# A change to a kernel

A Trainium2 kernel in raw Bass for eight cores. Each change is traced through the code before it is run; then its result is given, and at the end why.

## The inputs

From the reference program:

~~~python
D_MODEL = 1024
BATCH = 1
SEQ = 2048
DEPTH = 2
CHUNK = 64
Q_BLOCK = 128
N_A_LAYERS = DEPTH // 2
N_B_LAYERS = DEPTH - N_A_LAYERS
A_HEADS = 8
A_NOPE = 128
A_ROPE = 64
A_VDIM = 128
A_QK = A_NOPE + A_ROPE
A_Q_LORA = 384
A_KV_LORA = 256
A_WIDTH = A_HEADS * A_VDIM
A_IN = A_Q_LORA + A_KV_LORA + A_ROPE + A_WIDTH
ROPE_THETA = 10000.0
B_Q_HEADS = 16
B_KV_HEADS = 2
B_GROUP = B_Q_HEADS // B_KV_HEADS
B_HEAD_DIM = 64
B_WIDTH = B_Q_HEADS * B_HEAD_DIM
B_KV_WIDTH = B_KV_HEADS * B_HEAD_DIM
WINDOW = 128
WIN_CHUNKS = WINDOW // CHUNK
NUM_BUCKETS = 32
MAX_DISTANCE = 128
DEEPNORM_ALPHA = (2 * DEPTH) ** 0.25
DEEPNORM_BETA = (8 * DEPTH) ** -0.25
NORM_EPS = 1e-5
MASK_VALUE = -1e30
kernel_name = "yoco_mla_swa_sink_deepnorm"
_drawn_inputs = setup_inputs
def setup_inputs(seed: int = 0) -> dict:
    key = jax.random.key(seed)
    ks = jax.random.split(key, 14)
    f32 = jnp.float32
    nrm = lambda k, shape, scale: jax.random.normal(k, shape, f32) * scale
    return {
        "x": nrm(ks[0], (BATCH, SEQ, D_MODEL), 1.0),
        "w_in_a": nrm(ks[1], (N_A_LAYERS, D_MODEL, A_IN), D_MODEL ** -0.5),
        "q_norm_a": 1.0 + nrm(ks[2], (N_A_LAYERS, A_Q_LORA), 0.02),
        "kv_norm_a": 1.0 + nrm(ks[3], (N_A_LAYERS, A_KV_LORA), 0.02),
        "w_uq_a": nrm(ks[4], (N_A_LAYERS, A_Q_LORA, A_HEADS * A_QK), A_Q_LORA ** -0.5),
        "w_ukv_a": nrm(ks[5], (N_A_LAYERS, A_KV_LORA, A_HEADS * (A_NOPE + A_VDIM)), A_KV_LORA ** -0.5),
        "w_o_a": nrm(ks[6], (N_A_LAYERS, A_WIDTH, D_MODEL), A_WIDTH ** -0.5 * DEEPNORM_BETA),
        "w_kv_shared": nrm(ks[7], (D_MODEL, 2 * B_KV_WIDTH), D_MODEL ** -0.5),
        "w_in_b": nrm(ks[8], (N_B_LAYERS, D_MODEL, 2 * B_WIDTH), D_MODEL ** -0.5),
        "sinks_b": nrm(ks[9], (N_B_LAYERS, B_Q_HEADS), 0.5),
        "w_o_b": nrm(ks[10], (N_B_LAYERS, B_WIDTH, D_MODEL), B_WIDTH ** -0.5 * DEEPNORM_BETA),
        "rel_bias_table": nrm(ks[11], (NUM_BUCKETS, B_Q_HEADS), 0.2),
        "ln_gain": 1.0 + nrm(ks[12], (DEPTH, D_MODEL), 0.02),
        "ln_bias": nrm(ks[13], (DEPTH, D_MODEL), 0.02),
    }
def setup_inputs(seed=0):
    import zlib
    import numpy as np
    out = dict(_drawn_inputs(seed))
    spreads = {}
    factors = {'w_in_a': 2.914,
     'q_norm_a': 8.0,
     'kv_norm_a': 8.0,
     'w_uq_a': 3.316,
     'w_ukv_a': 2.898,
     'w_o_a': 2.892,
     'sinks_b': 38.97,
     'rel_bias_table': 8.0}
    for name, (base, spread) in spreads.items():
        noise = np.random.default_rng([zlib.crc32(name.encode()), seed]).standard_normal(out[name].shape)
        drawn = base * np.exp(spread * noise) if base else spread * noise
        out[name] = __import__('jax').numpy.asarray(drawn.astype(out[name].dtype))
    for name, factor in factors.items():
        out[name] = (out[name] * factor).astype(out[name].dtype)
    return out
~~~

## The kernel

This version passes the check below. Parts that the changes do not touch are left out, as marked.

~~~python
import math
import numpy as np
import concourse.bass as bass
from concourse import mybir
F32 = mybir.dt.float32
F32R = mybir.dt.float32r
ALU = mybir.AluOpType
ACT = mybir.ActivationFunctionType
AX = mybir.AxisListType
P = 128
D = 1024
S = 2048
NCORES = 8
KD = D // P
CH = 512
# ... lines 16 to 20 left out
Q_LORA, KV_LORA, ROPE, NOPE, VD, HA = 384, 256, 64, 128, 128, 8
QT, KT = Q_LORA // P, KV_LORA // P
HALF = ROPE // 2
GATE0 = Q_LORA + KV_LORA + ROPE
SCALE = float(NOPE + ROPE) ** -0.5
OWN = S // NCORES
BLOCKS = OWN // P + 1
NQ = BLOCKS * P
FIRST = S // P - BLOCKS
# ... lines 30 to 32 left out
HB, BD, GROUPS, BUCKETS = 16, 64, 2, 32
BAND = 2 * P
LINE = 3 * P
PAIRS = HB // 2
LEAD = KD
XR = 12
OR = 3
NOWN = QT + KD
# ... lines 41 to 46 stand in the diff
    if count > 0:
        eng.wait_ge(sem, count)
def product(nc, out, wh, wl, ah, al, first, last):
    nc.tensor.matmul(out, wh, ah, start=first, stop=False)
    nc.tensor.matmul(out, wh, al, start=False, stop=False)
    return nc.tensor.matmul(out, wl, ah, start=False, stop=last)
def attention_steps():
# ... lines 54 to 61 left out
    def behind(h, i, work):
# ... lines 63 to 70 left out
        for n in range(max(len(work), len(softmax))):
            last = softmax[n // every:n // every + 1] if (n + 1) % every == 0 else []
# ... lines 73 to 89 left out
def build(nc, x_t, x_rows_in, w_kv_a, w_own, gains, key_turn_in, key_table_in, key_mask_in, query_mask_in, w_u, w_up, w_ring, w_kv,
# ... lines 91 to 93 left out
    def at(name, where, shape, dt=F32):
        return nc.alloc_sbuf_tensor_at(name, shape, dt, offset=BASE + int(where * KB))
# ... lines 96 to 119 left out
    small = lambda name, n, shape: at(name, 220 + n / 32, shape)
# ... lines 121 to 146 left out
    w_raw, w_lo = ([at(f"w_{x}{s}", a, [P, D], dt) for s, (a, _) in enumerate(ring)] for x, dt in (("raw", F32), ("lo", F32R)))
    w_hi = [at(f"w_hi{s}", a, [P, D], F32R) for s, (_, a) in enumerate(ring)]
    g_hi, g_lo = (at(f"gated_{x}", a, [P, HA, NQ], F32R) for x, a in (("hi", 158), ("lo", 170)))
    kvw_raw, kvw_lo = (at(x, 137, [P, 2, KD, P], dt) for x, dt in (("kvw_raw", F32), ("kvw_lo", F32R)))
    kvw_hi = at("kvw_hi", 64, [P, 2, KD, P], F32R)
    x_own = at("x_own", 72, [P, BLOCKS, D])
# ... lines 153 to 160 stand in the diff
    affine_a = at("affine_a", 206, [P, 2, D])
    sink = at("sink", 214, [P, HB])
    swa_query_mask = at("swa_query_mask", 215, [P, OWN])
    one_hot = at("one_hot", 216, [BUCKETS, LINE])
    rel_tab = at("rel_tab", 217.5, [BUCKETS, HB])
# ... lines 166 to 178 stand in the diff
    sems = lambda name, n: [sem(f"{name}{i}") for i in range(n)]
    WP = KD
    wkv_loaded, wkv_hi_done, wkv_split = sems("wkv_loaded", WP), sem("wkv_hi_done"), sem("wkv_split")
    x_loaded, x_hi_done, x_split, x_used = sems("x_loaded", XR), sem("x_hi_done"), sem("x_split"), sem("x_used")
    own_loaded, own_hi_done, own_split, own_done = sems("own_loaded", OR), sem("own_hi_done"), sem("own_split"), sem("own_done")
    own_read = sem("own_read")
    consts_in, gain_in, table_in, consts_set = sem("consts_in"), sem("gain_in"), sem("table_in"), sem("consts_set")
    mask_in, mask_done, key_mask_done = sem("mask_in"), sem("mask_done"), sem("key_mask_done")
    kv_read, sq_done, sq_split, ssq_done = sem("kv_read"), sem("sq_done"), sem("sq_split"), sem("ssq_done")
    sq_added, sq_hi_done = sem("sq_added"), sem("sq_hi_done")
# ... lines 189 to 191 left out
    rms_done, rinv_k, c_done, c_hi, ckv_split = sem("rms_done"), sem("rinv_k"), sem("c_done"), sem("c_hi"), sem("ckv_split")
    rms_q_done, rinv_q, cq_done, cq_hi_done, cq_split = (
        sem(x) for x in ("rms_q_done", "rinv_q", "cq_done", "cq_hi_done", "cq_split"))
    rk_low, rk_parts, rk_sum, rk_hi, kr_split = (sem(x) for x in ("rk_low", "rk_parts", "rk_sum", "rk_hi", "kr_split"))
# ... lines 196 to 206 left out
    LATE_BLOCK = HA * BLOCKS - 2
# ... lines 208 to 210 left out
    u_loaded, up_loaded, u_hi_done, up_hi_done, u_split, up_split = (
        sem(x) for x in ("u_loaded", "up_loaded", "u_hi_done", "up_hi_done", "u_split", "up_split"))
    work_done, work_hi, work_free = sem("work_done"), sem("work_hi"), sem("work_free")
    score_done, max_done, top_done, neg_done = sem("score_done"), sem("max_done"), sem("top_done"), sem("neg_done")
    exp_done, sum_done, rinv_done, norm_done = sem("exp_done"), sem("sum_done"), sem("rinv_done"), sem("norm_done")
    rq_parts, rq_sum, rq_hi, rq_split = sem("rq_parts"), sem("rq_sum"), sem("rq_hi"), sem("rq_split")
    pv_done, gated_done, zeroed = sem("pv_done"), sem("gated_done"), sem("zeroed")
    w_loaded, w_hi_done, w_split, w_used = sems("w_loaded", WR), sem("w_hi_done"), sem("w_split"), sem("w_used")
    def w_ready(eng, m):
        eng.wait_ge(w_split, m + 1)
    HIGH_FILL = [("w", 1, 0), ("w", 1, 1), ("w", 2, 0), ("w", 2, 1), ("g", 0), ("w", 3, 0), ("w", 3, 1), ("g", 1), ("w", 4, 0),
                 ("w", 4, 1), ("g", 2), ("g", 3), ("g", 4), ("g", 5)]
    LOW_FILL = [(), (), ("w", 1, 0), ("w", 1, 1), ("w", 2, 0), ("w", 2, 1), ("g", 0), ("w", 3, 0), ("w", 3, 1), ("g", 1),
# ... lines 224 to 230 stand in the diff
    x_own_in, affine_in, affine_b_in, tail_in = sems("x_own_in", BLOCKS), sem("affine_in"), sem("affine_b_in"), sem("tail_in")
    half_done, half_added = sem("half_done"), sem("half_added")
    stat_done, mean_done, std_done, rstd_done = sem("stat_done"), sem("mean_done"), sem("std_done"), sem("rstd_done")
    centred, row_done, pool_row_scaled, pool_row_done, out_stored = (
        sem(x) for x in ("centred", "row_done", "pool_row_scaled", "pool_row_done", "out_stored"))
    x_turned, x_turn_hi, x_turn_split = sem("x_turned"), sem("x_turn_hi"), sem("x_turn_split")
    kv_done, k_hi_done, k_done, v_copied, v_turned, v_hi_done, v_done = (
        sem(x) for x in ("kv_done", "k_hi_done", "k_done", "v_copied", "v_turned", "v_hi_done", "v_done"))
    tile_done, gate_b_done, qb_hi_done, qb_split, qmask_done = (
# ... lines 240 to 246 stand in the diff
    last_exp = score_no(HA - 1, BLOCKS - 1, NCH - 1) + 1
    all_pv = HA * KBS
    with nc.Block() as block:
        @block.sync
        def _(sp):
            def load_x(j):
                need(sp, x_used, j - XR + 1)
                sp.dma_start(x_raw[:, j % XR, :], x_t[j]).then_inc(x_loaded[j % XR], 16)
            def load_own(o):
                need(sp, own_done, o - OR + 1)
                sp.dma_start(own_raw[:, o % OR, :, :], w_own[o]).then_inc(own_loaded[o % OR], 16)
            for p in range(WP):
                k = slice(p, p + 1)
# ... lines 260 to 293 left out
            def load_w(m):
                before = m - WR
# ... lines 296 to 321 left out
            for seq, t in enumerate(ORDER):
                sp.dma_start(x_own[:, seq, :], x_rows_in[t]).then_inc(x_own_in[seq], 16)
                if seq == 0:
                    for n, src in enumerate((ln_gain[0], ln_bias[0])):
                        sp.dma_start(affine_a[:, n, :], src.partition_broadcast(P)).then_inc(affine_in, 16)
            sp.wait_ge(g_split, HA)
            sp.dma_start(swa_key_mask[BD:, :], swa_key_mask_in).then_inc(tail_in, 16)
            for n, src in enumerate((ln_gain[1], ln_bias[1])):
                sp.dma_start(affine_b[:, n, :], src.partition_broadcast(P)).then_inc(affine_b_in, 16)
            bands = bass.AP(tensor=line.tensor, offset=P - 1, ap=[[LINE - 1, P], [P * LINE, HB], [1, BAND]])
            def load_bias(n):
                need(sp, swa_max, 4 * (n - 1))
                sp.dma_start(bias[:, n % 2, :, :], bands[:, 2 * n:2 * n + 2, :]).then_inc(bias_in[n % 2], 16)
            for m in range(WR, 2 * KD):
                load_w(m)
            sp.wait_ge(half_done, 2 * BLOCKS)
# ... lines 338 to 347 stand in the diff
                sp.wait_ge(row_done, BLOCKS + n + 1)
                cols = slice(n * CH, (n + 1) * CH)
                sp.dma_start(out[P:, cols], y_rows[:, 2, cols]).then_inc(out_stored, 16)
            sp.wait_ge(out_stored, 48)
        @block.gpsimd
        def _(pool):
# ... lines 354 to 357 left out
            def rotate_key(c):
# ... lines 359 to 362 left out
                pool.tensor_tensor(both, both, key_turn[:, c, :], ALU.mult).then_inc(rk_parts, 1)
# ... lines 364 to 366 left out
            def key_low(c):
                keys = slice(c * CH, (c + 1) * CH)
# ... lines 369 to 391 left out
            def rotate_queries(p):
# ... lines 393 to 399 left out
                for n in range(4):
                    to, from_ = (slice(x * HALF, (x + 1) * HALF) for x in (n, n ^ 1))
                    pool.tensor_tensor(swapped[to], raw[from_], sin[from_], ALU.mult).then_inc(rq_parts, 1)
                    pool.wait_ge(rq_parts, 5 * p + n + 1)
                pool.tensor_tensor(rotated, raw, cos, ALU.mult).then_inc(rq_parts, 1)
                pool.wait_ge(rq_parts, 5 * p + 5)
                pool.tensor_tensor(rotated, rotated, swapped, ALU.add).then_inc(rq_sum, 1)
# ... lines 407 to 410 left out
            for h in range(HA):
                if h + 1 < HA:
                    split_u(h + 1)
                for i in range(BLOCKS):
                    normalise(h, i)
                    if i == 0 and h % 2 == 1 and h + 1 < HA:
# ... lines 417 to 436 stand in the diff
            pool.wait_ge(centred, BLOCKS + 1)
            y = y_rows[:, 1, :]
            pool.tensor_scalar(y, y, rstd[:, BLOCKS % 2, 1:2], 1.0, ALU.mult, ALU.mult).then_inc(pool_row_scaled, 1)
            pool.wait_ge(pool_row_scaled, 1)
            pool.tensor_tensor(y, y, affine_b[:, 1, :], ALU.add).then_inc(pool_row_done, 1)
        @block.tensor
        def _(pe):
# ... lines 444 to 454 left out
            for c in range(NCH):
                need(pe, kv_read, c - 1)
                need(pe, c_done, (c - 1) * KT)
                for k in range(KD):
# ... lines 459 to 461 left out
                    for n in range(KT):
                        cols = slice(n * P, (n + 1) * P)
# ... lines 464 to 467 left out
                    last = nc.tensor.matmul(o, w_rope[:, k, :], x_lo[:, j % XR, :], start=False, stop=k == KD - 1)
# ... lines 469 to 472 left out
            for o in range(NOWN):
# ... lines 474 to 477 left out
                else:
                    before = max(p for p in range(o) if own_bank(p) is own_bank(o))
# ... lines 480 to 483 left out
                for k in range(KD):
                    s = ((NCH - 1) * KD + k) % XR
                    last = product(nc, own_bank(o)[:, 0:NQ], own_hi[:, o % OR, k, :], own_lo[:, o % OR, k, :],
# ... lines 487 to 498 left out
            for st in STEPS:
                if st[0] == "QN" or st[0] == "QR":
# ... lines 501 to 509 left out
                    for j in range(QT):
                        cols = slice(c0 + j * P, c0 + (j + 1) * P)
                        last = product(nc, out_[:, 0:NQ], hi[:, cols], lo[:, cols], cq_hi[:, j, :], cq_lo[:, j, :],
# ... lines 513 to 525 left out
                elif st[0] == "V":
# ... lines 527 to 529 left out
                    for half in range(2):
                        keys = slice((2 * jj + half) * P, (2 * jj + half + 1) * P)
                        o = out_[:, half * 2 * VD:(half + 1) * 2 * VD]
                        for j in range(KT):
                            cols = slice(j * 2 * VD, (j + 1) * 2 * VD)
                            last = product(nc, o, ckv_hi[:, j, keys], ckv_lo[:, j, keys], up_hi[:, cols], up_lo[:, cols],
                                           j == 0, j == KT - 1)
                    last.then_inc(work_done, 1)
                elif st[0] == "S":
# ... lines 539 to 553 left out
                    keys, rows = slice(kb * CH, kb * CH + width(i, kb)), slice(i * P, (i + 1) * P)
# ... lines 555 to 560 left out
                elif st[0] == "T":
# ... lines 562 to 567 left out
                    for i in range(i0, BLOCKS):
                        last = nc.tensor.transpose(out_[:, i * P:(i + 1) * P],
# ... lines 570 to 590 left out
            def turn_rows(seq, t):
                pe.wait_ge(row_done, seq + 1)
                for b in range(2):
                    need(pe, x_turn_split, 2 * seq + b - 1)
                    for j in range(4):
                        k = b * 4 + j
                        last = nc.tensor.transpose(bank[4 + b][:, j * P:(j + 1) * P], y_rows[:, t, k * P:(k + 1) * P], ident[:, :])
                    last.then_inc(x_turned, 1)
            rows = lambda t: slice(t * P, (t + 1) * P)
            for seq, t in enumerate(ORDER):
                if seq == 0:
                    pe.wait_ge(exp_done, last_exp)
                need(pe, half_added, 2 * (seq - 1))
                s = 2 * (seq % 2)
                for k in range(KD):
# ... lines 606 to 608 left out
                    for n in range(2):
                        cols = slice(n * CH, (n + 1) * CH)
                        last = product(nc, bank[s + n][:, :], g_hi[:, k, rows(t)], g_lo[:, k, rows(t)],
                                       w_hi[slot(k)][:, cols], w_lo[slot(k)][:, cols], k == 0, k == KD - 1)
                        if k == KD - 1:
                            last.then_inc(half_done, 1)
                    if seq == BLOCKS - 1 and k < KD - 1:
                        last.then_inc(w_used, 1)
                    if seq == BLOCKS - 1 and k == 5:
# ... lines 618 to 642 stand in the diff
                                       k == 0, k == KD - 1)
                    last.then_inc(kv_done, 1)
            def turn_values():
                pe.wait_ge(v_copied, 1)
# ... lines 647 to 660 stand in the diff
                if n == 0:
                    pe.wait_ge(k_done, GROUPS)
                    pe.wait_ge(half_added, 2 * BLOCKS)
                    pe.wait_ge(qmask_done, 4)
                need(pe, swa_max, 4 * n)
                for a in range(2):
# ... lines 667 to 674 stand in the diff
                for b in range(2):
                    need(pe, swa_turn_split, 2 * (n - 1) + b + 1)
                    if n == 0:
                        pe.wait_ge(x_turn_split, 6)
                    for j in range(4):
                        key, row, a = TILES[4 * b + j]
                        at_ = (key - row) * P
                        last = nc.tensor.transpose(bank[4 + b][:, j * P:(j + 1) * P], prob_b[:, n % 2, 2 * a + row, at_:at_ + P],
                                                   ident[:, :])
                    last.then_inc(swa_turned, 1)
            def swa_values(n):
                kv = n // (PAIRS // GROUPS)
                pe.wait_ge(swa_turn_split, 2 * n + 2)
                if n == 0:
                    pe.wait_ge(v_done, 1)
                    pe.wait_ge(k_done, GROUPS)
                need(pe, swa_gated, 2 * (n - 1))
                out_ = bank[6 + n % 2]
                for key, t0, t1, o0 in ((1, 2, 6, 0), (0, 0, 2, 0), (2, 6, 8, 2 * P)):
                    hi, lo = (x[:, n % 2, t0:t1, :].rearrange("p a n -> p (a n)") for x in (ptb_hi, ptb_lo))
                    o = out_[:, o0:o0 + (t1 - t0) * P]
                    for x, (a, b) in enumerate(((vs_hi, hi), (vs_hi, lo), (vs_lo, hi))):
                        last = nc.tensor.matmul(o, a[:, key, kv, :], b, start=key == 1 and x == 0, stop=key == 2 and x == 2,
                                                skip_group_check=True)
                last.then_inc(swa_pv, 1)
            def output_b(t, n, k0, k1):
                for k in range(k0, k1):
# ... lines 702 to 704 left out
                    cols = slice(n * CH, (n + 1) * CH)
                    last = product(nc, bank[2 * (1 - t) + n][:, :], gb_hi[:, k, rows(t)], gb_lo[:, k, rows(t)],
                                   w_hi[slot(m)][:, cols], w_lo[slot(m)][:, cols], k == 0, k == KD - 1)
                if k1 == KD:
                    last.then_inc(half_done, 1)
            for n in range(PAIRS + 5):
# ... lines 711 to 718 stand in the diff
                    output_b(0, 1, 0, 3)
                    output_b(0, 0, 2, 3)
                elif n == PAIRS + 2:
                    output_b(0, 0, 3, 4)
                    output_b(0, 1, 3, 4)
                    pe.wait_ge(swa_max, 4 * PAIRS)
                    output_b(1, 0, 0, 3)
                elif n == PAIRS + 3:
# ... lines 727 to 745 left out
        def _(act):
            copy = lambda out_, in_: nc.scalar.activation(out_, in_, ACT.Copy)
# ... lines 748 to 763 left out
            def key_swap(c):
                act.wait_ge(kv_read, c + 1)
                for n in range(2):
                    to = slice(ROPE + n * HALF, ROPE + (n + 1) * HALF)
# ... lines 768 to 772 left out
            def key_high(c):
                keys = slice(c * CH, (c + 1) * CH)
# ... lines 775 to 783 left out
            def kv_high(c):
                keys = slice(c * CH, (c + 1) * CH)
# ... lines 786 to 861 left out
            def w_high(m):
                act.wait_ge(w_loaded[slot(m)], 16 * (m // WR + 1))
                copy(w_hi[slot(m)][:, :], w_raw[slot(m)][:, :]).then_inc(w_hi_done, 1)
            def w_high_half(m, half):
# ... lines 866 to 868 left out
                cols = slice(half * CH, (half + 1) * CH)
                last = copy(w_hi[slot(m)][:, cols], w_raw[slot(m)][:, cols])
# ... lines 871 to 876 left out
            for st in STEPS:
# ... lines 878 to 899 left out
                elif st[0] == "E":
# ... lines 901 to 905 left out
                    nc.scalar.activation(prob_of(b, kb * CH, kb * CH + width(i, kb)), bank[kb][:, 0:width(i, kb)], ACT.Exp,
                                         bias=nmax[:, b % 2:b % 2 + 1], scale=SCALE,
# ... lines 908 to 925 left out
            def root(row):
                act.wait_ge(mean_done, row + 1)
                nc.scalar.activation(rstd[:, row % 2, 0:1], mv[:, 1:2], ACT.Sqrt, bias=eps[:, 0:1], scale=1.0).then_inc(std_done, 1)
            def turn_high(seq, t):
                for b in range(2):
                    act.wait_ge(x_turned, 2 * seq + b + 1)
                    copy(xt_hi[:, b * 4:(b + 1) * 4, t * P:(t + 1) * P],
                         bank[4 + b][:, :].rearrange("p (a n) -> p a n", a=4)).then_inc(x_turn_hi, 1)
            root(0)
            act.wait_ge(kvw_loaded, 16)
            copy(kvw_hi[:, :, :, :], kvw_raw[:, :, :, :]).then_inc(kvw_hi_done, 1)
            w_high(KD)
            turn_high(0, ORDER[0])
            root(1)
            for m in range(KD + 1, KD + 4):
                w_high(m)
            turn_high(1, ORDER[1])
# ... lines 943 to 1001 stand in the diff
                    need(act, swa_pv, n - 1)
                    copy(ptb_hi[:, n % 2, 4 * b:4 * b + 4, :].rearrange("p a n -> p (a n)"), bank[4 + b][:, :]).then_inc(swa_turn_hi, 1)
            def gated_high(n):
# ... lines 1005 to 1011 stand in the diff
                if n - 6 in LATE:
# ... lines 1013 to 1024 stand in the diff
        @block.vector
        def _(dve):
            tt = nc.vector.tensor_tensor
            def low(dst, src, hi):
                return tt(dst, src, r(hi), ALU.subtract)
            def wkv_low(p):
                k = slice(p, p + 1)
                dve.wait_ge(wkv_hi_done, 2 * p + 2)
                low(w_rope[:, k, ROPE:], wkv_raw[:, k, LAT:], w_rope[:, k, 0:ROPE]).then_inc(wkv_split, 1)
                low(wkv_lo[:, k, 0:LAT], wkv_raw[:, k, 0:LAT], wkv_hi[:, k, :]).then_inc(wkv_split, 1)
            def x_low(j):
                dve.wait_ge(x_hi_done, j + 1)
                low(x_lo[:, j % XR, :], x_raw[:, j % XR, :], x_hi[:, j % XR, :]).then_inc(x_split, 1)
            def own_low(o):
                dve.wait_ge(own_hi_done, o + 1)
                low(own_lo[:, o % OR, :, :], own_raw[:, o % OR, :, :], own_hi[:, o % OR, :, :]).then_inc(own_split, 1)
# ... lines 1041 to 1065 left out
            def kv_low(c):
                keys = slice(c * CH, (c + 1) * CH)
# ... lines 1068 to 1115 left out
            def w_low(m):
                dve.wait_ge(w_hi_done, m + 1)
                low(w_lo[slot(m)][:, :], w_raw[slot(m)][:, :], w_hi[slot(m)][:, :]).then_inc(w_split, 1)
# ... lines 1119 to 1190 left out
            def add_half(row, t, x, bank0, n):
                y, cols = y_rows[:, t, :], slice(n * CH, (n + 1) * CH)
# ... lines 1193 to 1219 left out
            def turn_low(seq, t):
                for b in range(2):
                    dve.wait_ge(x_turn_hi, 2 * seq + b + 1)
                    to = (slice(None), slice(b * 4, (b + 1) * 4), slice(t * P, (t + 1) * P))
                    low(xt_lo[to], bank[4 + b][:, :].rearrange("p (a n) -> p a n", a=4), xt_hi[to]).then_inc(x_turn_split, 1)
            dve.wait_ge(affine_in, 32)
            for seq, t in enumerate(ORDER):
                dve.wait_ge(x_own_in[seq], 16)
                layer_norm(seq, t, x_own[:, seq, :], 2 * (seq % 2), affine_a)
                if seq == 0:
                    w_low(KD)
                if seq == 1:
                    w_low(KD + 1)
                if seq < 2:
                    turn_low(seq, t)
                if seq == 1:
                    w_low(KD + 2)
                    w_low(KD + 3)
                    dve.wait_ge(kvw_hi_done, 1)
                    low(kvw_lo[:, :, :, :], kvw_raw[:, :, :, :], kvw_hi[:, :, :, :]).then_inc(kvw_split, 1)
# ... lines 1240 to 1263 stand in the diff
                    dve.wait_ge(tail_in, 64)
                for u in range(4):
# ... lines 1266 to 1282 stand in the diff
                    hi, lo = (x[:, n % 2, 4 * b:4 * b + 4, :].rearrange("p a n -> p (a n)") for x in (ptb_hi, ptb_lo))
# ... lines 1284 to 1289 stand in the diff
                    g = gate_b[part, n, :].rearrange("p (b n) -> p b n", b=2)
                    tt(g, src, g, ALU.mult).then_inc(swa_gated, 1)
# ... lines 1292 to 1298 stand in the diff
                if 6 <= n < PAIRS + 3:
                    gating(n - 6)
                if 4 <= n < PAIRS + 4:
                    swa_turn_low(n - 4)
                if n - 6 in LATE:
                    gated_low(n - 6)
                if 1 <= n <= PAIRS:
# ... lines 1306 to 1313 stand in the diff
            dve.wait_ge(affine_b_in, 32)
            first, second = BLOCKS, BLOCKS + 1
            for n in range(2):
                add_half(first, 1, y_rows[:, 1, :], 2, n)
            centre(first, 1, affine_b)
# ... lines 1319 to 1323 left out
            for n in range(2):
                scaled(second, 2, affine_b, slice(n * CH, (n + 1) * CH))
def rope_constants():
    power = -np.arange(HALF, dtype=np.float32) / np.float32(HALF)
    inv = (10000.0 ** power.astype(np.float64)).astype(np.float32)
    angle = inv[:, None] * np.arange(S, dtype=np.float32)[None, :]
    c, s = np.cos(angle), np.sin(angle)
# ... lines 1331 to 1360 left out
def tiles(w):
    return w.reshape(KD, P, -1, P).transpose(2, 1, 0, 3)
def kernel(**inputs):
    import concourse.bacc as bacc
    from concourse.bass_utils import run_bass_kernel_spmd
    nc = bacc.Bacc("TRN2", target_bir_lowering=False, num_devices=1, dynamic_dma_scratch_size=1024)
    a = {k: np.asarray(v) for k, v in inputs.items()}
    x, w_in = a["x"][0], a["w_in_a"][0]
    uq = a["w_uq_a"][0].reshape(QT, P, HA, NOPE + ROPE).transpose(2, 1, 0, 3)
    uqr = uq[..., NOPE:].reshape(HA // 2, 2, P, QT, ROPE).transpose(0, 2, 3, 1, 4).reshape(HA // 2, P, -1)
# ... lines 1371 to 1378 stand in the diff
        "gains": np.concatenate([a["kv_norm_a"][0], a["q_norm_a"][0]]).reshape(KT + QT, P).T,
        "w_u": np.concatenate([uq[..., :NOPE].reshape(HA, P, -1), ukv[..., :NOPE].reshape(HA, P, -1)], -1),
        "w_up": np.concatenate([uv, uqr], -1), "w_ring": w_ring,
        "w_kv": tiles(a["w_kv_shared"]).transpose(1, 0, 2, 3), "ln_gain": a["ln_gain"], "ln_bias": a["ln_bias"],
        "sinks": a["sinks_b"][0], "rel_table": a["rel_bias_table"], "onehot": bucket_constants(),
        "ident": np.eye(P, dtype=np.float32),
    }
    same = {k: np.ascontiguousarray(v) for k, v in same.items()}
    table = rope_constants()
    turn = np.concatenate([table[:, 0], table[HALF:, 1], table[:HALF, 1]])
    maps = []
    for core in range(NCORES):
        shift = S - (core + 1) * OWN
        rotated = np.roll(x, shift, axis=0)
        km, qm, ks, qs = mask_constants(core)
        own = {
            "x_t": rotated.reshape(NCH, CH, KD, P).transpose(0, 2, 3, 1).reshape(NCH * KD, P, CH),
# ... lines 1396 to 1406 left out
~~~

## The check

Each version is built for the chip and then run in the instruction-level simulator with its race detector on. The run must end, and the outputs must be finite and agree with the reference within bounds. A version can fail by a data race, a semaphore race, a deadlock, NaN or inf, wrong values, a read of memory that it has not written, or a refusal by the build. The simulator fills memory that was never written with NaN and refuses most reads of bytes that still belong to an earlier tile.

## Change 1, to the kernel above

~~~diff
--- before.py
+++ after.py
@@ -41,6 +41,9 @@
 WARM = 10
 WR = 9
 NW = 4 * KD
+TILE_ORDER = [("g", 0), ("g", 1), ("g", 2), ("g", 3), ("q", 0), ("q", 1), ("q", 2), ("g", 4), ("q", 3), ("g", 5), ("q", 4), ("g", 6),
+              ("q", 5), ("q", 6), ("g", 7), ("q", 7)]
+FILLS = {2: 4, 3: 5, 4: 6, 6: 7}
 def r(ap):
     return ap.bitcast(F32)
 def need(eng, sem, count):
@@ -153,8 +156,8 @@
     y_rows = at("y_rows", 84, [P, BLOCKS, D])
     affine_b = at("affine_b", 96, [P, 2, D])
     xt_hi, xt_lo = (at(f"xt_{x}", a, [P, KD, NQ], F32R) for x, a in (("hi", 104), ("lo", 116)))
-    k_st = at("k_st", 128, [P, GROUPS, NQ], F32R)
-    k_hm = at("k_hm", 131, [P, GROUPS, NQ], F32R)
+    k_hh = at("k_hh", 128, [P, GROUPS, NQ], F32R)
+    k_lm = at("k_lm", 131, [P, GROUPS, NQ], F32R)
     vs_hi, vs_lo = (at(f"vs_{x}", a, [P, BLOCKS, GROUPS, P], F32R) for x, a in (("hi", 146), ("lo", 149)))
     v_turn = at("v_turn", 152, [P, NQ])
     swa_key_mask = at("swa_key_mask", 153.5, [P, NQ])
@@ -166,13 +169,11 @@
     line_sb = at("line_sb", 218, [HB, LINE])
     gate_b = at("gate_b", 72, [P, PAIRS, OWN])
     gb_hi, gb_lo = (at(f"gated_b_{x}", a, [P, PAIRS, OWN], F32R) for x, a in (("hi", 137), ("lo", 174)))
-    prob_b = at("prob_b", 64, [P, 2, 4, BAND])
+    prob_b = at("prob_b", 182, [P, 2, 4, BAND + 2])
     bias = at("bias", 158, [P, 2, 2, BAND])
     ptb_hi, ptb_lo = (at(f"ptb_{x}", a, [P, 2, 8, P], F32R) for x, a in (("hi", 162), ("lo", 206)))
-    qb_hh = at("qb_hh", 80, [P, 2, 2, OWN], F32R)
-    qb_lm = at("qb_lm", 170, [P, 2, 2, OWN], F32R)
-    mxb, nmaxb, sumb, rinvb, esink, den = (small(x, 12 + n, [P, 2, 4]) for n, x in
-                                          enumerate(("mxb", "nmaxb", "sumb", "rinvb", "esink", "den")))
+    qb = [at(f"qb{s}", a, [P, 2, 2, OWN], F32R) for s, a in enumerate((80, 170))]
+    mxb, nmaxb, sumb, rinvb = (small(x, 12 + n, [P, 2, 4]) for n, x in enumerate(("mxb", "nmaxb", "sumb", "rinvb")))
     bank = [nc.alloc_psum_tensor(f"bank{i}", [P, CH], F32) for i in range(8)]
     line = nc.dram_tensor("bias_line", [HB, P, LINE], F32).ap()
     sem = lambda name: nc.alloc_semaphore(name)
@@ -224,7 +225,9 @@
                 ("w", 4, 0), ("w", 4, 1), ("g", 2), ("g", 3), ("g", 4), ("g", 5)]
     EARLY = 5
     LATE = range(PAIRS - 3, PAIRS)
-    tile_bank = lambda n: bank[(2, 3, 6, 7)[n] if n < 4 else 2 + n % 2]
+    place = {t: i for i, t in enumerate(TILE_ORDER)}
+    def tile_out(i):
+        return bank[6 + i if i < 2 else 2 + i % 2][:, 0:OWN]
     slot = lambda m: (m + 8) % WR
     g_hi_done, g_split = sem("g_hi_done"), sem("g_split")
     kvw_loaded, kvw_hi_done, kvw_split = sem("kvw_loaded"), sem("kvw_hi_done"), sem("kvw_split")
@@ -240,7 +243,7 @@
         sem(x) for x in ("tile_done", "gate_b_done", "qb_hi_done", "qb_split", "qmask_done"))
     line_made, line_copied, line_stored, bias_in = sem("line_made"), sem("line_copied"), sem("line_stored"), sems("bias_in", 2)
     swa_scored, swa_max, swa_neg, swa_exp, swa_sink = (sem(x) for x in ("swa_scored", "swa_max", "swa_neg", "swa_exp", "swa_sink"))
-    swa_den, swa_rinv, swa_norm = sem("swa_den"), sem("swa_rinv"), sem("swa_norm")
+    gates_done, swa_rinv, swa_norm = sem("gates_done"), sem("swa_rinv"), sem("swa_norm")
     swa_turned, swa_turn_hi, swa_turn_split = sem("swa_turned"), sem("swa_turn_hi"), sem("swa_turn_split")
     swa_pv, swa_gated, gb_hi_done, gb_split = sem("swa_pv"), sem("swa_gated"), sem("gb_hi_done"), sem("gb_split")
     ORDER = (1, 2, 0)
@@ -338,10 +341,11 @@
             sp.wait_ge(line_stored, 16)
             load_bias(0)
             load_bias(1)
+            BIAS_BEHIND = {23: (2,), 26: (3,), 28: (4,), 29: (5,), 31: (6, 7)}
             for m in range(2 * KD, NW):
                 load_w(m)
-                if m >= 3 * KD + 2:
-                    load_bias(m - 3 * KD)
+                for n in BIAS_BEHIND.get(m, ()):
+                    load_bias(n)
             sp.wait_ge(pool_row_done, 1)
             sp.dma_start(out[0:P, :], y_rows[:, 1, :]).then_inc(out_stored, 16)
             for n in range(2):
@@ -417,20 +421,30 @@
                         rotate_queries((h + 1) // 2)
                 if h % 2 == 0 and h + 2 < HA:
                     split_up(h // 2 + 1)
+            def sink_column(n):
+                need(pool, swa_exp, 4 * (n - 1))
+                to = prob_b[:, n % 2, :, BAND:BAND + 1].rearrange("p (a b) n -> p a (b n)", a=2)
+                pool.tensor_copy(to, sink[:, 2 * n:2 * n + 2].unsqueeze(2).broadcast_to([P, 2, 2])).then_inc(swa_sink, 1)
             def swa_normalise(n):
                 pool.wait_ge(swa_rinv, n + 1)
                 for u in range(4):
-                    tile = prob_b[:, n % 2, u, :]
+                    tile = prob_b[:, n % 2, u, 0:BAND]
                     pool.tensor_scalar(tile, tile, rinvb[:, n % 2, u:u + 1], 1.0, ALU.mult, ALU.mult).then_inc(swa_norm, 1)
             def gated_split(n):
                 pool.wait_ge(swa_gated, 2 * n + 2)
                 pool.tensor_copy(gb_hi[:, n, :], gate_b[:, n, :]).then_inc(gb_hi_done, 1)
                 pool.wait_ge(gb_hi_done, n + 1)
                 pool.tensor_tensor(gb_lo[:, n, :], gate_b[:, n, :], r(gb_hi[:, n, :]), ALU.subtract).then_inc(gb_split, 1)
+            pool.wait_ge(tail_in, 64)
+            pool.wait_ge(swa_scored, 2)
+            for n in range(2):
+                sink_column(n)
             for n in range(PAIRS):
                 if n >= 4:
                     gated_split(n - 4)
                 swa_normalise(n)
+                if n + 2 < PAIRS:
+                    sink_column(n + 2)
             gated_split(PAIRS - 4)
             pool.wait_ge(affine_b_in, 32)
             pool.wait_ge(rstd_done, BLOCKS + 1)
@@ -618,25 +632,29 @@
                         turn_rows(1, ORDER[1])
                 if seq == 1:
                     turn_rows(0, ORDER[0])
-            def tile(n):
-                m = KD + n
-                if n == 0:
+            def tile(*of):
+                i = place[of]
+                m = KD + i
+                if i == 0:
                     pe.wait_ge(x_turn_split, 4)
+                elif i == 2:
                     pe.wait_ge(half_added, 4)
-                elif n >= 4:
-                    before = max(p for p in range(n) if tile_bank(p) is tile_bank(n))
-                    pe.wait_ge(gate_b_done, min(before + 1, KD))
-                    if before >= KD:
-                        pe.wait_ge(qb_split, 2 * (before + 1 - KD))
+                elif i >= 4:
+                    kind, before = TILE_ORDER[i - 2]
+                    if kind == "g":
+                        pe.wait_ge(gate_b_done, before + 1)
+                    else:
+                        pe.wait_ge(qb_split, 2 * before + 2)
                 w_ready(pe, m)
                 for k in range(KD):
                     cols = slice(k * P, (k + 1) * P)
-                    last = product(nc, tile_bank(n)[:, 0:OWN], w_hi[slot(m)][:, cols], w_lo[slot(m)][:, cols],
+                    last = product(nc, tile_out(i), w_hi[slot(m)][:, cols], w_lo[slot(m)][:, cols],
                                    xt_hi[:, k, P:], xt_lo[:, k, P:], k == 0, k == KD - 1)
                 last.then_inc(tile_done, 1)
             def keys_and_values():
                 pe.wait_ge(x_turn_split, 6)
                 pe.wait_ge(kvw_split, 1)
+                pe.wait_ge(gate_b_done, 2)
                 for j, out_ in ((1, bank[7]), (0, bank[6])):
                     for k in range(KD):
                         last = product(nc, out_[:, 0:NQ], kvw_hi[:, j, k, :], kvw_lo[:, j, k, :], xt_hi[:, k, :], xt_lo[:, k, :],
@@ -647,14 +665,11 @@
                 for j in range(BLOCKS):
                     last = nc.tensor.transpose(bank[7][:, j * P:(j + 1) * P], v_turn[:, j * P:(j + 1) * P], ident[:, :])
                 last.then_inc(v_turned, 1)
-            for n in range(KD):
-                tile(n)
-                if n == 4:
+            for n in range(4):
+                tile("g", n)
+                if n == 2:
                     turn_rows(2, ORDER[2])
-                if n == 6:
-                    keys_and_values()
-                if n == 7:
-                    turn_values()
+            keys_and_values()
             def swa_scores(n):
                 kv = n // (PAIRS // GROUPS)
                 pe.wait_ge(qb_split, 2 * n + 2)
@@ -667,8 +682,8 @@
                     for b in range(2):
                         o = bank[a][:, b * BAND:(b + 1) * BAND]
                         q, keys = slice(b * P, (b + 1) * P), slice(b * P, b * P + BAND)
-                        nc.tensor.matmul(o, qb_hh[:, n % 2, a, q], k_st[:, kv, keys], start=True, stop=False)
-                        nc.tensor.matmul(o, qb_lm[:, n % 2, a, q], k_hm[:, kv, keys], start=False, stop=True).then_inc(swa_scored, 1)
+                        nc.tensor.matmul(o, qb[n % 2][:, a, 0, q], k_hh[:, kv, keys], start=True, stop=False)
+                        nc.tensor.matmul(o, qb[n % 2][:, a, 1, q], k_lm[:, kv, keys], start=False, stop=True).then_inc(swa_scored, 1)
             TILES = [(0, 0, 0), (0, 0, 1), (1, 0, 0), (1, 0, 1), (1, 1, 0), (1, 1, 1), (2, 1, 0), (2, 1, 1)]
             def swa_turn(n):
                 pe.wait_ge(swa_norm, 4 * n + 4)
@@ -711,8 +726,13 @@
                 if 2 <= n < PAIRS + 2:
                     swa_scores(n - 2)
                 if n < PAIRS:
-                    tile(KD + n)
+                    tile("q", n)
+                    if n in FILLS:
+                        tile("g", FILLS[n])
+                    if n == 0:
+                        turn_values()
                 elif n == PAIRS:
+                    pe.wait_ge(gate_b_done, KD)
                     output_b(0, 0, 0, 2)
                 elif n == PAIRS + 1:
                     pe.wait_ge(qb_split, 2 * PAIRS)
@@ -943,59 +963,60 @@
             root(2)
             nc.scalar.preload_act_table_set("silu_and_others")
             def gate_tile(n):
-                act.wait_ge(tile_done, n + 1)
-                nc.scalar.activation(gate_b[:, n, :], tile_bank(n)[:, 0:OWN], ACT.Silu).then_inc(gate_b_done, 1)
-            GATE_TURNS = [(12, 13), (14, 15), (16, 17), (18,), (19,), (20,), (21,), (22,)]
-            for n in range(KD):
-                if n == 0:
-                    act.wait_ge(half_added, 4)
-                gate_tile(n)
-                for m in GATE_TURNS[n]:
-                    w_high(m)
-                if n == 4:
-                    turn_high(2, ORDER[2])
-                if n == 6:
-                    act.wait_ge(kv_done, 1)
-                    copy(v_turn[:, :], bank[7][:, 0:NQ]).then_inc(v_copied, 1)
-                    act.wait_ge(kv_done, 2)
-                    for kv in range(GROUPS):
-                        src = bank[6][kv * BD:(kv + 1) * BD, 0:NQ]
-                        copy(k_st[0:BD, kv, :], src).then_inc(k_hi_done, 1)
-                        copy(k_hm[0:BD, kv, :], src).then_inc(k_hi_done, 1)
-                        if kv == 0:
-                            act.wait_ge(tail_in, 80)
-                        copy(k_hm[BD:, kv, :], swa_key_mask[BD:, :]).then_inc(k_hi_done, 1)
-                if n == 7:
-                    act.wait_ge(v_turned, 1)
-                    for kv in range(GROUPS):
-                        for twice in range(2):
-                            copy(vs_hi[:, :, kv, twice * BD:(twice + 1) * BD],
-                                 bank[7][:, 0:NQ].rearrange("p (a n) -> p a n", a=BLOCKS)[:, :, kv * BD:(kv + 1) * BD])\
-                                .then_inc(v_hi_done, 1)
-            nc.scalar.preload_act_table_set("exp_and_others")
+                act.wait_ge(tile_done, place["g", n] + 1)
+                nc.scalar.activation(gate_b[:, n, :], tile_out(place["g", n]), ACT.Silu if n < 4 else ACT.Copy).then_inc(gate_b_done, 1)
+            def late_gates():
+                act.wait_ge(gate_b_done, KD)
+                nc.scalar.activation(gate_b[:, 4:, :], gate_b[:, 4:, :], ACT.Silu).then_inc(gates_done, 1)
+            act.wait_ge(half_added, 4)
+            gate_tile(0)
+            w_high(12)
+            w_high(13)
+            gate_tile(1)
             act.wait_ge(half_done, 2 * BLOCKS)
+            act.wait_ge(half_added, 2 * BLOCKS)
             for s in range(2):
                 for a in range(2):
-                    copy(qb_lm[BD:, s, a, :], swa_query_mask[BD:, :]).then_inc(qmask_done, 1)
+                    copy(qb[s][BD:, a, 1, :], swa_query_mask[BD:, :]).then_inc(qmask_done, 1)
+            w_high(14)
+            w_high(15)
+            gate_tile(2)
+            turn_high(2, ORDER[2])
+            w_high(16)
+            w_high(17)
+            gate_tile(3)
+            nc.scalar.preload_act_table_set("exp_and_others")
+            act.wait_ge(tail_in, 80)
+            for kv in range(GROUPS):
+                copy(k_lm[BD:, kv, :], swa_key_mask[BD:, :]).then_inc(k_hi_done, 1)
+            w_high(18)
+            act.wait_ge(kv_done, 1)
+            copy(v_turn[:, :], bank[7][:, 0:NQ]).then_inc(v_copied, 1)
+            act.wait_ge(kv_done, 2)
+            for kv in range(GROUPS):
+                src = bank[6][kv * BD:(kv + 1) * BD, 0:NQ]
+                for twice in range(2):
+                    copy(k_hh[twice * BD:(twice + 1) * BD, kv, :], src).then_inc(k_hi_done, 1)
+            def values_high():
+                act.wait_ge(v_turned, 1)
+                for kv in range(GROUPS):
+                    for twice in range(2):
+                        copy(vs_hi[:, :, kv, twice * BD:(twice + 1) * BD],
+                             bank[7][:, 0:NQ].rearrange("p (a n) -> p a n", a=BLOCKS)[:, :, kv * BD:(kv + 1) * BD])\
+                            .then_inc(v_hi_done, 1)
             def query_high(n):
-                act.wait_ge(tile_done, KD + n + 1)
-                if n == 0:
-                    act.wait_ge(half_added, 2 * BLOCKS)
+                act.wait_ge(tile_done, place["q", n] + 1)
                 need(act, swa_scored, 4 * (n - 1))
                 for a in range(2):
-                    src = bank[2 + n % 2][a * BD:(a + 1) * BD, 0:OWN]
-                    for twice in range(2):
-                        nc.scalar.activation(qb_hh[twice * BD:(twice + 1) * BD, n % 2, a, :], src, ACT.Copy, scale=BD ** -0.5)\
-                            .then_inc(qb_hi_done, 1)
+                    src = tile_out(place["q", n])[a * BD:(a + 1) * BD].unsqueeze(1).broadcast_to([BD, 2, OWN])
+                    nc.scalar.activation(qb[n % 2][0:BD, a, :, :], src, ACT.Copy, scale=BD ** -0.5).then_inc(qb_hi_done, 1)
             def swa_softmax(n):
                 act.wait_ge(swa_neg, n + 1)
+                act.wait_ge(swa_sink, n + 1)
                 for u in range(4):
-                    p = prob_b[:, n % 2, u, :]
+                    p = prob_b[:, n % 2, u, 0:BAND + 1]
                     nc.scalar.activation(p, p, ACT.Exp, bias=nmaxb[:, n % 2, u:u + 1], scale=1.0,
                                          accum_out=sumb[:, n % 2, u:u + 1]).then_inc(swa_exp, 1)
-                for a in range(2):
-                    nc.scalar.activation(esink[:, n % 2, 2 * a:2 * a + 2], nmaxb[:, n % 2, 2 * a:2 * a + 2], ACT.Exp,
-                                         bias=sink[:, 2 * n + a:2 * n + a + 1], scale=1.0).then_inc(swa_sink, 1)
             def swa_turn_high(n):
                 for b in range(2):
                     act.wait_ge(swa_turned, 2 * n + b + 1)
@@ -1005,7 +1026,7 @@
                 act.wait_ge(swa_gated, 2 * n + 2)
                 act.wait_ge(gb_split, n)
                 copy(gb_hi[:, n, :], gate_b[:, n, :]).then_inc(gb_hi_done, 1)
-            TURNS = {3: 23, 4: 24, 5: 25, 6: 26, 7: 27, 8: 28, 9: 29, 10: 30, 11: 31}
+            TURNS = {n: n + 19 for n in range(13)}
             for n in range(PAIRS + 5):
                 if 4 <= n < PAIRS + 4:
                     swa_turn_high(n - 4)
@@ -1013,12 +1034,18 @@
                     gated_high(n - 6)
                 if 1 <= n <= PAIRS:
                     query_high(n - 1)
+                if n - 1 in FILLS:
+                    gate_tile(FILLS[n - 1])
                 if 2 <= n < PAIRS + 2:
                     swa_softmax(n - 2)
-                if n in TURNS:
-                    w_high(TURNS[n])
                 if n == PAIRS + 1:
+                    nc.scalar.preload_act_table_set("silu_and_others")
+                if n == PAIRS + 2:
+                    late_gates()
                     nc.scalar.preload_act_table_set("sqrt_and_others")
+                w_high(TURNS[n])
+                if n == 1:
+                    values_high()
             gated_high(PAIRS - 1)
             for t in range(2):
                 root(BLOCKS + t)
@@ -1240,24 +1267,25 @@
             for n in range(4, KD):
                 w_low(KD + n)
             turn_low(2, ORDER[2])
-            for m in range(2 * KD, 2 * KD + 4):
+            for m in range(2 * KD, 2 * KD + 3):
                 w_low(m)
             dve.wait_ge(k_hi_done, 3 * GROUPS)
             for kv in range(GROUPS):
-                low(k_st[BD:, kv, :], bank[6][kv * BD:(kv + 1) * BD, 0:NQ], k_st[0:BD, kv, :]).then_inc(k_done, 1)
-            dve.wait_ge(v_hi_done, 4)
-            for kv in range(GROUPS):
-                for twice in range(2):
-                    to = (slice(None), slice(None), kv, slice(twice * BD, (twice + 1) * BD))
-                    last = low(vs_lo[to], bank[7][:, 0:NQ].rearrange("p (a n) -> p a n", a=BLOCKS)[:, :, kv * BD:(kv + 1) * BD],
-                               vs_hi[to])
-            last.then_inc(v_done, 1)
+                low(k_lm[0:BD, kv, :], bank[6][kv * BD:(kv + 1) * BD, 0:NQ], k_hh[0:BD, kv, :]).then_inc(k_done, 1)
+            def values_low():
+                dve.wait_ge(v_hi_done, 4)
+                for kv in range(GROUPS):
+                    for twice in range(2):
+                        to = (slice(None), slice(None), kv, slice(twice * BD, (twice + 1) * BD))
+                        last = low(vs_lo[to], bank[7][:, 0:NQ].rearrange("p (a n) -> p a n", a=BLOCKS)[:, :, kv * BD:(kv + 1) * BD],
+                                   vs_hi[to])
+                last.then_inc(v_done, 1)
             def query_low(n):
-                dve.wait_ge(qb_hi_done, 4 * n + 4)
+                dve.wait_ge(qb_hi_done, 2 * n + 2)
                 for a in range(2):
-                    src = bank[2 + n % 2][a * BD:(a + 1) * BD, 0:OWN]
-                    nc.vector.scalar_tensor_tensor(out=qb_lm[0:BD, n % 2, a, :], in0=src, scalar=BD ** -0.5,
-                                                   in1=r(qb_hh[0:BD, n % 2, a, :]), op0=ALU.mult, op1=ALU.subtract).then_inc(qb_split, 1)
+                    src = tile_out(place["q", n])[a * BD:(a + 1) * BD]
+                    nc.vector.scalar_tensor_tensor(out=qb[n % 2][BD:, a, 0, :], in0=src, scalar=BD ** -0.5,
+                                                   in1=r(qb[n % 2][0:BD, a, 0, :]), op0=ALU.mult, op1=ALU.subtract).then_inc(qb_split, 1)
             def swa_maxima(n):
                 dve.wait_ge(bias_in[n % 2], 16 * (n // 2 + 1))
                 if n == 0:
@@ -1266,17 +1294,15 @@
                     a, b = u // 2, u % 2
                     dve.wait_ge(swa_scored, 4 * n + 2 * a + 2)
                     need(dve, swa_turned, 2 * (n - 1))
-                    nc.vector.tensor_tensor_reduce(prob_b[:, n % 2, u, :], bank[a][:, b * BAND:(b + 1) * BAND], bias[:, n % 2, a, :],
+                    nc.vector.tensor_tensor_reduce(prob_b[:, n % 2, u, 0:BAND], bank[a][:, b * BAND:(b + 1) * BAND], bias[:, n % 2, a, :],
                                                    1.0, sink[:, 2 * n + a:2 * n + a + 1], ALU.add, ALU.max,
                                                    mxb[:, n % 2, u:u + 1]).then_inc(swa_max, 1)
                 dve.wait_ge(swa_max, 4 * n + 4)
                 nc.vector.tensor_scalar(nmaxb[:, n % 2, :], mxb[:, n % 2, :], -1.0, None, ALU.mult).then_inc(swa_neg, 1)
             def swa_inverse(n):
                 dve.wait_ge(swa_exp, 4 * n + 4)
-                dve.wait_ge(swa_sink, 2 * n + 2)
-                tt(den[:, n % 2, :], sumb[:, n % 2, :], esink[:, n % 2, :], ALU.add).then_inc(swa_den, 1)
-                dve.wait_ge(swa_den, n + 1)
-                nc.vector.reciprocal(rinvb[:, n % 2, :], den[:, n % 2, :]).then_inc(swa_rinv, 1)
+                need(dve, swa_norm, 4 * (n - 1))
+                nc.vector.reciprocal(rinvb[:, n % 2, :], sumb[:, n % 2, :]).then_inc(swa_rinv, 1)
             def swa_turn_low(n):
                 for b in range(2):
                     dve.wait_ge(swa_turn_hi, 2 * n + b + 1)
@@ -1284,6 +1310,8 @@
                     low(lo, bank[4 + b][:, :], hi).then_inc(swa_turn_split, 1)
             def gating(n):
                 dve.wait_ge(swa_pv, n + 1)
+                if n == 4:
+                    dve.wait_ge(gates_done, 1)
                 for a in range(2):
                     part = slice(a * BD, (a + 1) * BD)
                     src = bank[6 + n % 2][part, :].rearrange("p (b a n) -> p b a n", b=2, a=2)[:, :, a, :]
@@ -1292,7 +1320,7 @@
             def gated_low(n):
                 dve.wait_ge(gb_hi_done, n + 1)
                 low(gb_lo[:, n, :], gate_b[:, n, :], gb_hi[:, n, :]).then_inc(gb_split, 1)
-            LOWS = {0: 20, 1: 21, 2: 22, 3: 23, 4: 24, 5: 25, 6: 26, 7: 27, 8: 28, 9: 29, 10: 30, 11: 31}
+            LOWS = {n: n + 19 for n in range(13)}
             for n in range(PAIRS + 5):
                 if 2 <= n < PAIRS + 2:
                     swa_maxima(n - 2)
@@ -1306,8 +1334,9 @@
                     query_low(n - 1)
                 if 2 <= n < PAIRS + 2:
                     swa_inverse(n - 2)
-                if n in LOWS:
-                    w_low(LOWS[n])
+                w_low(LOWS[n])
+                if n == 1:
+                    values_low()
                 if n >= PAIRS + 2:
                     gating(n - 5)
             gated_low(PAIRS - 1)
@@ -1371,8 +1400,9 @@
     ukv = a["w_ukv_a"][0].reshape(KT, P, HA, NOPE + VD).transpose(2, 1, 0, 3)
     uv = ukv[..., NOPE:].reshape(HA // 2, 2, P, KT, VD).transpose(0, 2, 3, 1, 4).reshape(HA // 2, P, -1)
     w_in_b = a["w_in_b"][0]
-    w_ring = np.concatenate([a["w_o_a"][0].reshape(KD, P, D), tiles(w_in_b[:, D:]).reshape(KD, P, D),
-                             tiles(w_in_b[:, :D]).reshape(KD, P, D), a["w_o_b"][0].reshape(KD, P, D)])
+    tiles_b = {"g": tiles(w_in_b[:, D:]).reshape(KD, P, D), "q": tiles(w_in_b[:, :D]).reshape(KD, P, D)}
+    w_ring = np.concatenate([a["w_o_a"][0].reshape(KD, P, D), np.stack([tiles_b[kind][n] for kind, n in TILE_ORDER]),
+                             a["w_o_b"][0].reshape(KD, P, D)])
     same = {
         "w_kv_a": w_in[:, Q_LORA:GATE0].reshape(KD, P, -1).transpose(1, 0, 2),
         "w_own": tiles(np.concatenate([w_in[:, :Q_LORA], w_in[:, GATE0:]], 1)),
~~~

### Trace

1. Inventory, in the diff's order.
- `TILE_ORDER` and `FILLS` interleave gate and query tiles. `k_st`/`k_hm` become `k_hh`/`k_lm`.
- `prob_b` goes to 182 with 258 columns. `qb[s]` becomes [P, a, part, OWN]. `esink` and `den` go.
- `tile_out` uses bank 6, bank 7, then 2 + i % 2. `gates_done` replaces `swa_den`.
- SP: bias loads sit behind ring loads 23, 26, 28, 29, 31.
- Pool: `sink_column`. PE: new tile waits, keys earlier, new score operands.
- ACT: gates 4 to 7 copied raw, then one late Silu; prelude reordered; 257-column Exp.
- DVE: three prelude lows, `values_low`, inverse straight from `sumb`. Host: ring order.

2. Indices. Positions are g0..g3 = 0..3, q0 = 4, q1 = 5, q2 = 6, g4 = 7, q3 = 8, g5 = 9, q4 = 10, g6 = 11, q5 = 12, q6 = 13, g7 = 14, q7 = 15. PE emits g0..g3, then q n plus fills at n = 2, 3, 4, 6: exactly this order. The host stacks by the same list, so `m = KD + i` holds the right weights.

3. Bank reuse. i = 4 waits `gate_b_done` 3, i = 5 waits 4, i = 6 `qb_split` 2, i = 7 `qb_split` 4, i = 9 gate 5, i = 13 gate 7, i = 14 `qb_split` 12, i = 15 `qb_split` 14. Each names the last reader of that bank. `keys_and_values` waits `gate_b_done` 2 for banks 6 and 7. Output bank 2 waits `gate_b_done` 8 (g7), bank 3 waits `qb_split` 16 (q7).

4. Is dropping `half_added` 4 at i = 0 harmful? `x_turn_split` 4 needs the second row's turn, hence `row_done` 2, hence its halves were added. It is covered.

5. Score algebra. `qb[.., a, 0]` is [q_hi; q_lo] against `k_hh` = [k_hi; k_hi]. `qb[.., a, 1]` is [q_hi; query mask] against `k_lm` = [k_lo; key mask]. The sum is hi·hi + lo·hi + hi·lo + mask, as before. `query_low` has one PSUM and one SBUF tensor input, legal for VectorE. The high copy broadcasts one PSUM source over both parts.

6. Counts. `k_hi_done`: 2 masks + 4 copies = 6 = 3 * GROUPS. `qmask_done` 4. `qb_hi_done` gives 2 per pair, waited at 2n + 2. `query_high(n)` waits `swa_scored` 4(n - 1), so pair n - 2 was consumed.

7. The query mask copies now stand before `act.wait_ge(tail_in, 80)`. Is the mask loaded? The key mask is the fifth DMA, issued after `g_split`; the other four make 64. The `half_done` 6 wait lies behind PE work that probably includes the bias line, whose PE wait is left out. The printed lines leave this arrival undecided, though the data is requested far earlier. The overwritten bytes (`g_lo` at 170, `x_own` at 80) are freed by `half_done` 6 and `half_added` 6, both kept ahead.

8. Sink column. Pool writes column 256 of u = 2a + b with `sink[2n + a]`, matching `swa_maxima`. For n = 2 it waits `swa_exp` 4, so pair 0's Exp is finished; n = 9 never occurs. ACT waits `swa_sink` n + 1 and `swa_neg` n + 1 before reading 257 columns. The accumulator then holds sum plus exp(sink - max), the old `den`. The maximum includes the sink, so no overflow.

9. `sumb` reuse: Exp(n) follows `swa_neg` n + 1, which follows maxima(n) waiting `swa_turned` 2(n - 1); that needs normalise(n - 2), hence inverse(n - 2) finished. `rinvb` has the new `need(dve, swa_norm, 4 * (n - 1))`.

10. Space. `prob_b` takes 2·4·258·4 = 8256 B, from 182 KB to 190.0625 KB. `gb_lo` ends at 182. Whether a ring slot or anything live starts at or before 190 is in left-out lines; undecided.

11. Ring progress. Prelude highs and lows reach 18, then n + 19. PE needs m 14, 15 at n = 2; 18, 19 at n = 4; 21, 22 at n = 6; 23 at n = 7. Lows reach 19 at n = 0 and 22 at n = 3, so always ahead. Outputs start with 24, 25 at n = 8, lowered at n = 5, 6. Bias: load 28 needs tile 19 (g6, n = 4), then bias 4 serves maxima(4) at n = 6. Load 31 needs tile 22 (g7, n = 6), then biases 6 and 7 serve n = 8 and 9. No cycle in the printed waits.

12. A cycle between fills and turns? q4 at n = 4 now waits `qb_split` 8, that is `query_low(3)`, which on DVE stands behind `swa_turn_low(0)`, hence behind PE's turn(0). The old tile waited one pair less. If turn(0) were issued at PE n = 4 after the tile, this would deadlock. That call is left out. ACT opens n with `swa_turn_high(n - 4)`, and DVE opens with gating(n - 6) while the tail uses n - 5 at the end; this fits turn(n - 3) and values(n - 5) on PE. Then turn(0) is at n = 3 and values(0) at n = 5, before g7 at n = 6 waits behind gating(0). It closes under that inferred placement only.

13. Late gates. Gate 7 is copied at ACT n = 7; Silu runs at n = 10 after `gate_b_done` 8, with the table loaded after the last Exp at n = 9. Gating(4) waits `gates_done`. ACT reaches it past `swa_turn_high(6)`, which needs pv(4) and turn(6), neither needing gating(4). Pool's normalise(7) precedes `gated_split(4)`. Gates 0 to 3 are covered through PE's waits on `gate_b_done` 3 and 4.

14. Values: `v_copied` precedes the transpose into bank 7 at n = 0; `values_high` and `values_low` run at n = 1; values(0) waits `v_done` and `k_done`. `k_lm`'s mask half is written after attention's end.

15. Weighing. No certain fault appears. Open places are the bytes at 182 to 190.06 KB, the PE turn placement and the mask arrival. The riskiest new access is the Exp over column 256, closed by `act.wait_ge(swa_sink, n + 1)`. The version is expected to pass.

Verdict before the run: it passes the check (chance of passing: 72 in 100).

### Result

The version passed the check. It also gave the right result on a Trainium2 chip.

## Why change 1 passed

A near version failed with a data race:

~~~text
PsumBankConflict: PSUM bank conflict (core 0): PE WRITE(bank3) and the earlier Activation READ(bank3) both use PSUM bank 3, partitions 0-31, and nothing orders them: the earlier instruction is Activation instruction #501 and engine PE is only synchronized with Activation instructions through #495.
Prior Instruction I-6104 : ACT Activation wait:S[tile_done]>=6 out=[dt.float32r@qb1_178_set:[[1024, 64], [1, 512]]] in=[dt.float32@bank3_set+256:[[512, 64], [0, 2], [1, 256]], 0, 0.125, 0] func=ActivationFunctionType.Copy  update:S[qb_hi_done]++1
[cut]
~~~

From that version to this one:

~~~diff
--- before.py
+++ after.py
@@ -228,8 +228,5 @@
     place = {t: i for i, t in enumerate(TILE_ORDER)}
     def tile_out(i):
-        if i < 2:
-            return bank[6 + i][:, 0:OWN]
-        half = (i - 2) // 2 % 2
-        return bank[2 + i % 2][:, half * OWN:(half + 1) * OWN]
+        return bank[6 + i if i < 2 else 2 + i % 2][:, 0:OWN]
     slot = lambda m: (m + 8) % WR
     g_hi_done, g_split = sem("g_hi_done"), sem("g_split")
@@ -643,6 +640,6 @@
                 elif i == 2:
                     pe.wait_ge(half_added, 4)
-                elif i >= 6:
-                    kind, before = TILE_ORDER[i - 4]
+                elif i >= 4:
+                    kind, before = TILE_ORDER[i - 2]
                     if kind == "g":
                         pe.wait_ge(gate_b_done, before + 1)
~~~

The riskiest place is the reuse of banks 2 and 3 once gate and query tiles alternate. `tile_out` gives `bank[6 + i if i < 2 else 2 + i % 2]`, so from i = 4 on tile i shares its bank with tile i - 2. `kind, before = TILE_ORDER[i - 2]` names that tile, and `pe.wait_ge(qb_split, 2 * before + 2)` or the gate wait covers its last reader. For i = 7 (g4, bank 3) the previous tile is q1. The wait is `qb_split` 4, and `query_low(1)` reaches it only after `qb_hi_done` 4, so both engines have read.

The near version put tiles in half banks and waited on `TILE_ORDER[i - 4]`. There q1 sat at bank 3, column 256, which matches the message's `wait:S[tile_done]>=6` and `bank3_set+256`. Tile 7 took the other half of bank 3 and waited only for g3's gate copy. The printed part of the message does not name the PE instruction, but the code leaves only tile 7: tile 6 is in bank 2, and tile 9, the next in bank 3, waits for q1's `qb_split` 4. Tile 6 was shielded, because `swa_scores(0)` waits `qb_split` 2 before it.

The rule comes from the PSUM skill page and the message: two engines conflict on the same bank and 32-partition quadrant, even at disjoint columns.

The trace in hindsight. The forecast was right. Step 3 decided it: recounted, its values (3, 4, `qb_split` 2 and 4, gates 5 and 7, `qb_split` 12 and 14) each name the last reader of the reused bank. It skipped i = 8, 10, 11 and 12, which come to `qb_split` 6, 8, gate 6 and `qb_split` 10 and also hold. One detail of step 12 is false: the DVE loop opens with `swa_maxima(n - 2)`, and `gating(n - 6)` comes after it. That does not change the step's conclusion, because `swa_maxima(2)` at n = 4 waits `swa_turned` 2 and so also needs turn(0) before `query_low(3)`. Steps 7, 10 and 12 rested on left-out lines or an inferred placement of the PE turns. The pass settles all three for the simulated program: the masks are ordered, no live bytes clash at 182 to 190.0625 KB, and no cycle forms.

To carry over. When PSUM output tiles of several kinds are reordered or packed into half banks, find for each write the last tile in the same bank, not the same columns, and check that the wait covers every engine that reads it.
